# A change to a kernel

A Trainium2 kernel in Tile. Each change is traced through the code before it is run; then its result is given, and at the end why.

## The inputs

From the reference program:

~~~python
D_MODEL = 2048
BATCH = 1
SEQ = 512
DEPTH = 1
GRID_W = 64
CTX_LEN = 256
EPS = 1e-6
NEG_INF = -1e30
CONV_CH = D_MODEL // 4
CONV_K = 31
NA_HEADS = 16
NA_HD = D_MODEL // 32
NA_DIM = NA_HEADS * NA_HD
NA_KH_MAX = 8
NA_KW = 16
NA_QB = 16
NA_KB = 32
HG_HEADS = 4
HG_DK = D_MODEL // 16
HG_DV = HG_DK
HG_DIM = HG_HEADS * HG_DK
HG_CHUNK = 64
MIX_DIM = CONV_CH + NA_DIM + HG_DIM
OFF_NA = 2 * CONV_CH
OFF_HG = OFF_NA + 3 * NA_DIM
IN_DIM = OFF_HG + 5 * HG_DIM
N_GROUPS = 4
EXP_PER_GROUP = 8
N_EXPERTS = N_GROUPS * EXP_PER_GROUP
TOP_K = 2
D_EXPERT = D_MODEL // 4
MOE_BLOCK = 128
kernel_name = "hybrid_conv_natten_hgrn2_hmoe_dit"
_drawn_inputs = setup_inputs
def setup_inputs(seed: int = 0) -> dict:
    key = jax.random.key(seed)
    ks = jax.random.split(key, 26)
    f32 = jnp.float32
    D = D_MODEL
    inv = D ** -0.5
    def nrm(k, shape, s):
        return jax.random.normal(k, shape, f32) * s
    return {
        "x": nrm(ks[0], (BATCH, SEQ, D), 1.0),
        "c": nrm(ks[1], (BATCH, D), 1.0),
        "ctx": nrm(ks[2], (BATCH, CTX_LEN, D), 1.0),
        "c_ctx": nrm(ks[3], (D,), 1.0),
        "w_ada": nrm(ks[4], (DEPTH, D, 6 * D), 0.5 * inv),
        "b_ada": nrm(ks[5], (DEPTH, 6 * D), 0.02),
        "g_mix": 1.0 + nrm(ks[6], (DEPTH, D), 0.02),
        "g_ffn": 1.0 + nrm(ks[7], (DEPTH, D), 0.02),
        "w_in": nrm(ks[8], (DEPTH, D, IN_DIM), inv),
        "conv_w": nrm(ks[9], (DEPTH, CONV_K, CONV_CH), CONV_K ** -0.5),
        "conv_b": nrm(ks[10], (DEPTH, CONV_CH), 0.02),
        "conv_ln_g": 1.0 + nrm(ks[11], (DEPTH, CONV_CH), 0.02),
        "conv_ln_b": nrm(ks[12], (DEPTH, CONV_CH), 0.02),
        "na_rpb": nrm(ks[13], (DEPTH, NA_HEADS, 2 * NA_KH_MAX - 1, 2 * NA_KW - 1), 0.1),
        "hgrn_lb": nrm(ks[14], (DEPTH, 2, HG_DIM), 0.5),
        "hgrn_norm_g": 1.0 + nrm(ks[15], (DEPTH, HG_DIM), 0.02),
        "w_out": nrm(ks[16], (DEPTH, MIX_DIM, D), MIX_DIM ** -0.5),
        "w_router_group": nrm(ks[17], (DEPTH, D, N_GROUPS), inv),
        "b_router_group": nrm(ks[18], (DEPTH, N_GROUPS), 0.01),
        "w_router_expert": nrm(ks[19], (DEPTH, D, N_EXPERTS), inv),
        "b_router_expert": nrm(ks[20], (DEPTH, N_EXPERTS), 0.01),
        "w_exp_gate": nrm(ks[21], (DEPTH, N_EXPERTS, D, D_EXPERT), inv),
        "w_exp_up": nrm(ks[22], (DEPTH, N_EXPERTS, D, D_EXPERT), inv),
        "w_exp_down": nrm(ks[23], (DEPTH, N_EXPERTS, D_EXPERT, D), D_EXPERT ** -0.5),
        "g_final": 1.0 + nrm(ks[24], (D,), 0.02),
    }
def setup_inputs(seed=0):
    import zlib
    import numpy as np
    out = dict(_drawn_inputs(seed))
    spreads = {}
    factors = {'ctx': 2.679,
     'b_ada': 2.992,
     'g_mix': 8.0,
     'g_ffn': 4.912,
     'conv_b': 33.758,
     'conv_ln_g': 24.355,
     'conv_ln_b': 23.146,
     'na_rpb': 8.0,
     'hgrn_norm_g': 8.0,
     'b_router_group': 7.736,
     'b_router_expert': 8.0,
     'g_final': 8.318}
    for name, (base, spread) in spreads.items():
        noise = np.random.default_rng([zlib.crc32(name.encode()), seed]).standard_normal(out[name].shape)
        drawn = base * np.exp(spread * noise) if base else spread * noise
        out[name] = jnp.asarray(drawn.astype(out[name].dtype))
    for name, factor in factors.items():
        out[name] = (out[name] * factor).astype(out[name].dtype)
    return out
~~~

## The kernel

This version passes the check below. Parts that the changes do not touch are left out, as marked.

~~~python
from collections import deque
from contextlib import ExitStack
import concourse.bass as bass
import concourse.tile as tile
from concourse import mybir
from concourse._compat import with_exitstack
F32 = mybir.dt.float32
F32R = mybir.dt.float32r
BF16 = mybir.dt.bfloat16
U8 = mybir.dt.uint8
AF = mybir.ActivationFunctionType
ALU = mybir.AluOpType
AX = mybir.AxisListType
PSUM = bass.MemoryType.PSUM
P = 128
D = 2048
KT = D // P
T = 512
L = 256
S = T + L
ROWS = 8
CK = 31
HC = 4
NHEAD = 16
NE = 32
NL = 4 + NE
CAP = 64
EPS = 1e-6
RUN = 265
AHEAD = 20
NSTART = 6
LEAD = 2
SUMS = (3, 6, 9)
BUDGET, ATTN, MOST = 0.7, 1.0, 3
NW = 6
SPLITS = {0: (4,), 1: (5,), 2: (6, 7), 4: (8,), 5: (9,), 6: (10, 11), 8: (12,), 9: (13,), 10: (14,), 11: (15,)}
STEPS = (0, 3, 3, 2, 2, 1, 1, 1, 1, 1, 1, 0, 0)
FIRST = (6, 4, 4, 2)
BOTH = ("k", "v", "zf", "zb", "i")
HEAD = ("zf", "zb", "i", "hq", "g")
MIX_ORDER = [0, 1, 2, 3, 12, 13, 14, 15, 4, 5, 6, 7, 8, 9, 10, 11]
@with_exitstack
def hybrid_block_kernel(ctx: ExitStack, tc: tile.TileContext, I, out):
# ... lines 44 to 46 left out
    const = ctx.enter_context(tc.tile_pool(name="const", bufs=1))
    psum = ctx.enter_context(tc.tile_pool(name="psum", bufs=4, space=PSUM))
    def mmbank(name):
        return psum.tile([P, 512], F32, name=name, tag="mm")
    def bank(name):
        return psum.tile([P, 512], F32, name=name, tag="bg")
    s_work, s_x = (ctx.enter_context(ExitStack()) for _ in range(2))
    slab = ctx.enter_context(tc.tile_pool(name="slab", bufs=1))
    work = s_work.enter_context(tc.tile_pool(name="work", bufs=1))
    xpool = s_x.enter_context(tc.tile_pool(name="xpool", bufs=1, side="right"))
    vec = work.tile([P, I["vec"].shape[1]], F32, name="vec")
    nc.sync.dma_start(vec, I["vec"])
    cf = const.tile([P, 256], F32, name="cf")
    nc.sync.dma_start(cf, I["cf"])
    onesc = work.tile([P, P], F32, name="onesc")
    nc.gpsimd.memset(onesc, 1.0 / 512)
    ident = cf[:, 0:128]
    ones = cf[:, 128:256]
    c_in = vec[:, 0:32].rearrange("p (k t) -> p k t", t=2)
    b_ada = vec[:, 32:128]
    g_mix = vec[:, 128:144]
    g_ffn = vec[:, 144:160]
# ... lines 69 to 74 left out
    strips = vec[:, 302:306]
    sc = work.tile([P, KT, 2], F32, name="sc")
    nc.scalar.activation(sc, c_in, AF.Silu)
    mods = const.tile([P, 6, KT, 2], F32, name="mods")
    warm = const.tile([P, 1], F32, name="warm")
    def table(f):
        nc.scalar.activation(warm, ones[:, 0:1], f)
    table(AF.Ln)
    def rsqrt_newton(dst, v, r):
        nc.vector.scalar_tensor_tensor(v, v, -0.5, r, op0=ALU.mult, op1=ALU.mult)
        nc.vector.tensor_mul(v, v, r)
        nc.vector.scalar_tensor_tensor(dst, v, 1.5, r, op0=ALU.add, op1=ALU.mult)
    def t2(name, dtype=F32, shape=None):
        return work.tile(shape or [P, 512], dtype, name=name, tag="t2", bufs=27)
    def t1(name, dtype=F32, shape=None):
        return work.tile(shape or [P, 256], dtype, name=name, tag="t1", bufs=7)
    def raw(name, shape=None):
        return slab.tile(shape or [P, 512], F32, name=name, tag="raw", bufs=6)
    def small(name, w=1):
        return work.tile([P, w], F32, name=name, tag=f"s{w}", bufs=8)
    def split_tiles(n):
        return [slab.tile([P, n], F32R, name=name, tag=name, bufs=2) for name in ("wh", "wl")]
    def split(w, n=512, scale=None):
        wh, wl = split_tiles(n)
        if scale:
            nc.scalar.mul(wh, w, scale)
            nc.vector.scalar_tensor_tensor(wl, w, scale, wh.bitcast(F32), op0=ALU.mult, op1=ALU.subtract)
        else:
            nc.scalar.copy(wh, w)
            nc.vector.tensor_sub(wl, w, wh.bitcast(F32))
        return wh, wl
    cs = work.tile([P, KT, 32], F32, name="cs", tag="bias", bufs=2)
# ... lines 107 to 117 left out
    def head_load():
# ... lines 119 to 122 left out
        else:
            if q == 1:
                w = raw("w_ada")
            elif q in (0, 4):
                w = work.tile([P, 512], F32, name="w_ada", tag="kx", bufs=4)
# ... lines 128 to 131 left out
    def head_get(*key):
        while seq and (len(here) < AHEAD or key not in here):
            head_load()
        return here.pop(key)
# ... lines 136 to 145 left out
    xh = xpool.tile([P, KT, S], F32R, name="xh")
    xl = xpool.tile([P, KT, S], F32R, name="xl")
    def head_mm(k, q, acc):
        w = head_get("ada", k, q)
        for i in range(2):
            kt = 2 * q + i
            g = kt % 4
            nc.tensor.matmul(acc[32 * g:32 * g + 32, 0:256], cs[:, kt, :], w[:, 256 * i:256 * i + 256],
                             start=kt < 4, stop=kt >= KT - 4, tile_position=(0, 32 * g))
    def head_mods(k, a_s):
        pm = bank("pm")
        nc.tensor.matmul(pm[:, 0:2], a_s[:, 0:128], sel, start=True, stop=True)
        nc.tensor.matmul(pm[:, 2:4], a_s[:, 128:256], sel, start=True, stop=True)
        t = small("m2", 2)
        nc.vector.tensor_scalar(t, pm[:, 0:2], b_ada[:, 16 + k:17 + k], 1.0, op0=ALU.add, op1=ALU.add)
        nc.vector.tensor_scalar(mods[:, 1, k, :], pm[:, 2:4], b_ada[:, k:k + 1], None, op0=ALU.add)
        nc.vector.tensor_scalar(mods[:, 0, k, :], t, g_mix[:, k:k + 1], None, op0=ALU.mult)
    def modulated(k):
        x_t, a, b = xs[k], mods[:, 0, k, 0:1], mods[:, 1, k, 0:1]
        nc.scalar.activation(xh[:, k, 0:T], x_t, AF.Identity, bias=b, scale=a)
        nc.vector.tensor_scalar(x_t, x_t, a, b, op0=ALU.mult, op1=ALU.add)
        nc.vector.tensor_sub(xl[:, k, 0:T], x_t, xh[:, k, 0:T].bitcast(F32))
    def product(po, h, l, mh_, ml_, first, last):
        nc.tensor.matmul(po, h, mh_, start=first, stop=False)
        nc.tensor.matmul(po, h, ml_, start=False, stop=False)
        nc.tensor.matmul(po, l, mh_, start=False, stop=last)
    ps0 = {}
    wst = {}
    def start_product(k, u):
        if k == 0:
            ps0[u] = (mmbank if u < 4 else bank)(f"p_start{u}")
        wh, wl = wst[k, u // 3]
        sl = slice(128 * (u % 3), 128 * (u % 3) + 128)
        product(ps0[u], wh[:, sl], wl[:, sl], xh[:, k, 0:T], xl[:, k, 0:T], k == 0, k == KT - 1)
    def run(q, n):
        for _ in range(min(n, len(q))):
            q.popleft()()
# ... lines 183 to 188 left out
    def head_rows(k):
        acc = bank("acc")
        for q in range(8):
            head_mm(k, q, acc)
        a_s = t1("a_s")
        nc.scalar.copy(a_s, acc[:, 0:256])
        return a_s
    def head_tile(k):
        nc.vector.tensor_mul(xs[k], xs[k], rstd)
        for half in range(2):
            wst[k, half] = split(head_get("st", k, half)[:, 0:384], 384)
# ... lines 200 to 210 left out
    def context():
        acc = None
        for j, x_t in enumerate(xcs):
            sq = t2("sq", shape=[P, 2, L])
            nc.scalar.activation(sq, x_t, AF.Square)
            if j:
                nc.gpsimd.tensor_tensor(acc, acc, sq, op=ALU.add)
            else:
                acc = sq
            if j % 4 == 3:
                yield 0.1
        yield 0.1
        yield 0.0
        ssc = bank("ssc")
        for j in range(2):
            nc.tensor.matmul(ssc[:, 0:L], ones, acc[:, j], start=j == 0, stop=j == 1)
        v, r = t1("v1"), t1("r1")
        nc.vector.tensor_scalar(v, ssc[:, 0:L], 1.0 / D, EPS, op0=ALU.mult, op1=ALU.add)
        yield 0.3
        nc.scalar.activation(r, v, AF.Ln)
        nc.scalar.activation(r, r, AF.Exp, scale=-0.5)
        yield 0.1
        rsqrt_newton(r, v, r)
        yield 1.0
        rows = r[:, None, :].to_broadcast([P, 2, L])
        for j in range(LEAD + 8):
            if j < 8:
                nc.gpsimd.tensor_tensor(xcs[j], xcs[j], rows, op=ALU.mult)
            j -= LEAD
            if j < 0:
                continue
            for i in range(2):
                k, x_t = 2 * j + i, xcs[j][:, i]
                nc.scalar.activation(x_t, x_t, AF.Identity, bias=mods[:, 1, k, 1:2], scale=mods[:, 0, k, 1:2])
            h, l = (t[:, 2 * j:2 * j + 2, T:S] for t in (xh, xl))
            nc.scalar.copy(h, xcs[j])
            nc.gpsimd.tensor_tensor(l, xcs[j], h.bitcast(F32), op=ALU.subtract)
            yield 0.0
    cmask = work.tile([P, 3, 256], BF16, name="cmask")
    lmask = work.tile([P, 8, P], U8, name="lmask")
    for v in range(3):
        m = t1("cm")
        nc.sync.dma_start(m, I["cmask"][:, v])
        nc.gpsimd.tensor_copy(cmask[:, v], m)
    for v in range(0, 8, 4):
        m = t2("lm", shape=[P, 4, P])
        nc.sync.dma_start(m, I["lmask"][:, v:v + 4])
        nc.gpsimd.tensor_copy(lmask[:, v:v + 4], m)
    mix = {}
    taps = deque()
    stages = deque()
    mod_ops = deque()
    def step(n=1):
        cost, rest = 0.0, []
        for _ in range(n):
            while stages:
                try:
                    y = next(stages[0])
                    cost += y if isinstance(y, float) else 0.2
                    if callable(y):
                        cost += 0.8
                        rest.append(y)
                    break
                except StopIteration:
                    stages.popleft()
        return cost, rest
    def rest_of_mods():
        loads = deque()
        def load(j, kt):
            w = raw("w_ada2")
            nc.sync.dma_start(w, I["w_ada2"][j, :, kt])
            loads.append(w)
        seq = [(j, kt) for j in range(16) for kt in range(KT)]
        ahead = iter(seq)
        accs = {}
        def one(j, kt):
            nxt = next(ahead, None)
            if nxt:
                load(*nxt)
            if kt == 0:
                accs[j] = t2("m_acc")
                nc.vector.tensor_scalar(accs[j], loads.popleft(), sc[:, kt, 0:1], None, op0=ALU.mult)
            else:
                nc.vector.scalar_tensor_tensor(accs[j], loads.popleft(), sc[:, kt, 0:1], accs[j],
                                               op0=ALU.mult, op1=ALU.add)
        def total(j):
            a = accs.pop(j)
            sums = bank("sums")
            for i in range(4):
                nc.tensor.matmul(sums[32 * i:32 * i + 32, 0:128], ones[:, 0:32], a[:, cc(i)], start=True, stop=True,
                                 tile_position=(0, 32 * i))
            rows = t1("rows", shape=[P, 128])
            nc.scalar.copy(rows, sums[:, 0:128])
            yield
            pm = bank("pm")
            nc.tensor.matmul(pm[:, 0:4], rows, strips, start=True, stop=True)
            yield
            which, k0 = j // 4, 4 * (j % 4)
            m = mods[:, 2 + which, k0:k0 + 4, 0]
            nc.vector.tensor_tensor(m, pm[:, 0:4], b_ada[:, 32 + 16 * which + k0:36 + 16 * which + k0], op=ALU.add)
            if which == 2:
                nc.vector.tensor_scalar(m, m, 1.0, None, op0=ALU.add)
                nc.vector.tensor_mul(m, m, g_ffn[:, k0:k0 + 4])
        def first():
            load(*next(ahead))
            load(*next(ahead))
        mod_ops.append(first)
        sums = None
        for j, kt in seq:
            mod_ops.append(lambda j=j, kt=kt: one(j, kt))
            if j and kt in SUMS:
                mod_ops.append(sums)
            if kt == KT - 1:
                sums = lambda g=total(j): next(g, None)
        mod_ops.extend([sums] * 3)
    def conv_in(j, pa_, pg):
        hp = t2("hp")
        nc.scalar.activation(hp, pg, AF.Sigmoid)
        nc.vector.tensor_mul(hp, pa_, hp)
        mix[j] = t2(f"mix{j}")
        def tap(k):
            d = k - CK // 2
            if d == 0:
                nc.vector.tensor_scalar(mix[j], hp, conv_w[:, j, k:k + 1], conv_b[:, j:j + 1], op0=ALU.mult, op1=ALU.add)
                return
            o, i = slice(max(0, -d), T - max(0, d)), slice(max(0, d), T - max(0, -d))
            nc.vector.scalar_tensor_tensor(mix[j][:, o], hp[:, i], conv_w[:, j, k:k + 1], mix[j][:, o],
                                           op0=ALU.mult, op1=ALU.add)
        for k in [CK // 2] + [k for k in range(CK) if k != CK // 2]:
            taps.append(lambda k=k: tap(k))
    def conv_norm(calm):
        tot = t2("ctot")
        for j in range(3):
            nc.gpsimd.tensor_tensor(tot, mix[j + 1], tot if j else mix[0], op=ALU.add)
        yield
        yield
        mu = bank("mu")
        nc.tensor.matmul(mu, onesc, tot, start=True, stop=True)
        yield
        sqs = []
        for j in range(4):
            nc.vector.tensor_tensor(mix[j], mix[j], mu, op=ALU.subtract)
            sqs.append(t2("csq"))
            nc.scalar.activation(sqs[j], mix[j], AF.Square)
# ... lines 355 to 358 left out
        yield
        var = bank("var")
        nc.tensor.matmul(var, onesc, sqs[0], start=True, stop=True)
        yield
        v, r = t2("rs_v"), t2("rs_r")
        nc.vector.tensor_scalar(v, var, 1.0, EPS, op0=ALU.mult, op1=ALU.add)
        nc.scalar.activation(r, v, AF.Ln)
        yield
        nc.scalar.activation(r, r, AF.Exp, scale=-0.5)
# ... lines 368 to 377 left out
    def chunks(t):
        return t.rearrange("p (c t) -> p c t", t=P)
    def cc(c):
        return slice(128 * c, 128 * c + 128)
    def gate_of(pz, pzc):
        f, fc, k, kc = t2("f"), t1("fc"), t2("k"), t1("kc")
        nc.scalar.activation(f, pz, AF.Sigmoid)
        nc.scalar.activation(k, pz, AF.Sigmoid, scale=-1.0)
        nc.scalar.activation(fc, pzc[:, 0:L], AF.Sigmoid)
        nc.scalar.activation(kc, pzc[:, 0:L], AF.Sigmoid, scale=-1.0)
        return f, fc, k, kc
    def context_key(d, fc, kc):
        w = t1("wc")
        a, b = (w[:, L - 2::-1], fc[:, L - 1:0:-1]) if d == 0 else (w[:, 1:L], fc[:, 0:L - 1])
        e = L - 1 if d == 0 else 0
        nc.gpsimd.memset(w[:, e:e + 1], 1.0)
        nc.vector.tensor_tensor_scan(a, b, b, 1.0, op0=ALU.mult, op1=ALU.min)
        nc.vector.tensor_mul(w, w, kc)
        return w
    def gate_in(d, pz, pzc):
        f, fc, k, kc = gate_of(pz, pzc)
        return f, k, context_key(d, fc, kc)
    def copy_in(ps):
        v, vc = t2("iv"), t1("ivc")
        nc.scalar.copy(v, ps[0])
        nc.scalar.copy(vc, ps[1][:, 0:L])
        return v, vc
    def silu_in(pz, name):
        r = t2(name)
        nc.scalar.activation(r, pz, AF.Silu)
        return r
    def hgrn(h, z, vals, q, g):
# ... lines 410 to 414 left out
        A = t2("A")
        X, lv = {}, {}
        def end(d, m):
            return m - 1 if d == 0 else 0
# ... lines 419 to 434 left out
            def rest():
                for d in range(2):
                    n, f, e = near[d], 1 - near[d], end(d, m)
                    nc.vector.tensor_mul(v4(pp[d])[:, :, n], v4(pp[d])[:, :, n],
                                         v4(pp[d])[:, :, f, e:e + 1].to_broadcast(shp))
            return rest
        def products(b, keys, queries, other=0):
            for c in range(4):
                for j in range(2):
                    s_, t_ = 128 * c + 64 * j, 128 * c + 64 * (j ^ other)
                    nc.tensor.matmul(b[64 * j:64 * j + 64, t_:t_ + 64], keys[:, s_:s_ + 64], queries[:, t_:t_ + 64],
                                     start=True, stop=True, tile_position=(0, 64 * j))
        def quarter(t, j, i):
            return t[64 * j:64 * j + 64, :, 64 * i:64 * i + 64]
        def take(b, l):
            for j in range(2):
                if l == 6:
                    nc.scalar.copy(quarter(chunks(A), j, 1 - j), quarter(chunks(b), j, 1 - j))
                    continue
                mk = quarter(lmask, j, j)[:, l:l + 1].to_broadcast([64, 4, 64])
                to, new = quarter(chunks(A), j, j), quarter(chunks(b), j, j)
                if l == 0:
                    nc.vector.tensor_tensor(to, new, mk, op=ALU.mult)
                else:
                    nc.vector.copy_predicated(to, mk, new)
        def level_mm(l):
            b = lv[l] = bank("lv")
            products(b, *X.pop(l), l == 6)
        def level_take(l):
            take(lv.pop(l), l)
# ... lines 465 to 489 left out
        order = ((0, 1, 2, 3), (3, 2, 1, 0))
# ... lines 491 to 509 left out
        S_ = []
        for d in range(2):
            S_.append(work.tile([P, P], F32, name="S0", tag="st", bufs=4))
# ... lines 513 to 515 left out
        for n in range(4):
# ... lines 517 to 524 left out
            if n < 3:
                for d in range(2):
                    c = order[d][n]
                    s1 = work.tile([P, P], F32, name="S1", tag="st", bufs=4)
# ... lines 529 to 552 left out
    def by_unit(t):
        return t.rearrange("p (r u c) -> p u r c", r=ROWS, c=8)
    def units(t):
        return t.rearrange("p (u r c) -> p u r c", r=ROWS, c=8)
    def bias_of(h):
# ... lines 558 to 563 left out
        B = work.tile([P, 4, 256], F32, name="bias", tag="bias", bufs=2)
# ... lines 565 to 569 left out
        return B
    def pair_of(t, first, second, n=256):
        return bass.AP(tensor=t.tensor, offset=t.offset + first, ap=[list(t.ap[0]), [second - first, 2], [1, n]])
    HALF = (slice(0, 64), slice(64, 128))
    def keys_in(ps):
        kx = [work.tile([P, S], F32R, name="kx", tag="kx", bufs=4) for _ in range(2)]
        kl, klc = t2("kl", F32R), t1("klc", F32R)
        for h, hs in enumerate(HALF):
            nc.scalar.copy(units(kx[h][hs, 0:T]), by_unit(ps[0][hs]))
            nc.scalar.copy(kx[h][hs, T:S], ps[1][hs, 0:L])
            nc.vector.tensor_tensor(units(kl[hs]), by_unit(ps[0][hs]), units(kx[h][hs, 0:T].bitcast(F32)), op=ALU.subtract)
            nc.vector.tensor_tensor(klc[hs], ps[1][hs, 0:L], kx[h][hs, T:S].bitcast(F32), op=ALU.subtract)
        for h, hs in enumerate(HALF):
            nc.gpsimd.dma_start(kx[h][HALF[1 - h], 0:T], kl[hs])
            nc.gpsimd.dma_start(kx[h][HALF[1 - h], T:S], klc[hs])
        return kx
    def values_in(ps):
        t, c = t2("vT"), t1("vC")
        nc.scalar.copy(units(t), by_unit(ps[0]))
        nc.scalar.copy(c, ps[1][:, 0:L])
        return t, c
    def queries_in(ps):
        qx = [t2(f"qx{h}", F32R) for h in range(2)]
        ql = t2("ql", F32R)
        for h, hs in enumerate(HALF):
            nc.scalar.copy(units(qx[h][hs]), by_unit(ps[0][hs]))
            nc.gpsimd.dma_start(qx[h][HALF[1 - h]], qx[h][hs])
            nc.vector.tensor_tensor(units(ql[hs]), by_unit(ps[0][hs]), units(qx[h][hs].bitcast(F32)), op=ALU.subtract)
        return qx, ql
    def attention(p, kx, vv, qq):
        vT, vC = vv
        b = [bank(f"vt{i}") for i in range(3)]
        srcs = [vT[:, 64 * u:64 * u + 128] for u in range(7)] + [vC[:, 0:128], vC[:, 128:256]]
        for i, s_ in enumerate(srcs):
            nc.tensor.transpose(b[i // 4][:, cc(i % 4)], s_, ident)
        bias = [bias_of(2 * p + h) for h in range(2)]
        yield
        va_, vb_, vx = t2("va"), t2("vb"), t1("vx", shape=[P, 128])
        nc.vector.tensor_copy(va_, b[0])
        nc.scalar.copy(vb_, b[1])
        nc.vector.tensor_copy(vx, b[2][:, 0:128])
        vtile = [(va_, vb_, vx)[i // 4][:, cc(i % 4)] for i in range(9)]
        while "q" not in qq:
            yield
        yield
        qx, ql = qq["q"]
        o = None
        U0 = (0, 1, 3, 4)
        sS, sums, ptS = {}, {}, {}
        for n in range(7):
            j = n - 3
            if j >= 0:
                if o is None:
                    o = bank("o")
                for t in range(4):
                    vt = vtile[U0[j] + 2 * t] if t < 2 else vtile[5 + t]
                    for h, hs in enumerate(HALF):
                        nc.tensor.matmul(o[hs, cc(j)], vt[:, hs], ptS[j, h][:, cc(t)], start=t == 0, stop=t == 3,
                                         tile_position=(0, 64 * h))
            j = n - 1
            if 0 <= j < 4:
                for h in range(2):
                    rs = small("rs")
                    nc.vector.reciprocal(rs, sums[j, h])
                    nc.scalar.mul(sS[j, h], sS[j, h], rs)
            if n < 4:
                for h, hs in enumerate(HALF):
                    s_ps = bank("sc")
                    u = 64 * U0[n]
                    nc.tensor.matmul(s_ps, qx[h][:, cc(n)], pair_of(kx[h], u, T), start=True, stop=False)
                    nc.tensor.matmul(s_ps, ql[hs, cc(n)], pair_of(kx[h][hs], u, T), start=False, stop=True)
                    s_ = sS[n, h] = t2("s")
                    nm, sm = small("nm"), small("sm")
                    v = (0, 1, 1, 2)[n]
                    nc.vector.tensor_tensor_reduce(s_.rearrange("p (a b) -> p a b", a=2),
                                                   s_ps.rearrange("p (a b) -> p a b", a=2),
                                                   pair_of(bias[h], 256 * v, 768), -1.0, 3.0e38,
                                                   op0=ALU.add, op1=ALU.min, accum_out=nm)
                    nc.scalar.activation(s_, s_, AF.Exp, bias=nm, scale=-1.0, accum_out=sm)
                    sums[n, h] = sm
            j = n - 2
            if 0 <= j < 4:
                for h in range(2):
# ... lines 653 to 656 left out
                    if h:
                        nc.scalar.copy(x, pt)
                    else:
                        nc.vector.tensor_copy(x, pt)
            yield ATTN
        mix[4 + p] = t2(f"mix{4 + p}")
        nc.vector.tensor_copy(by_unit(mix[4 + p]), units(o))
        yield
    order = unit_order()
    jobs = deque()
    got = {}
    count = {"conv": 0, "h": 0, "p": 0}
    def finish(n, ps):
        if n == "a":
            got["a"] = ps[0]
        elif n == "gate":
            conv_in(count["conv"], got["a"], ps[0])
            count["conv"] += 1
        elif n in ("zf", "zb"):
            got[n] = gate_in(int(n == "zb"), *ps)
        elif n == "i":
            got[n] = copy_in(ps)
# ... lines 679 to 688 left out
        if all(m in got for m in HEAD):
# ... lines 690 to 693 left out
    def add_tick(load, mm, scale=None):
        ticks.append((load, mm, scale))
# ... lines 696 to 700 left out
            def load(w, q=q):
                nc.sync.dma_start(w, I["w_in"][u - NSTART, :, 4 * q:4 * q + 4])
# ... lines 703 to 718 left out
    n_in = len(ticks)
    mh, ml, halves = {}, {}, {}
    ob, pl = {}, {}
    TWO = (slice(0, NL), slice(64, 64 + NL))
    waiting = deque()
    def out_tile(dt, po):
        xt = ob["xt"].pop(dt)
# ... lines 726 to 734 left out
        waiting.append((dt, xt))
        while waiting and (dt % 2 or dt == KT - 2):
            k, x_ = waiting.popleft()
            sl = TWO[k % 2]
            nc.tensor.matmul(pl["log"][sl], ob["wrs"][:, k], x_, start=k < 2, stop=k >= KT - 2,
                             tile_position=(0, sl.start))
        if dt == KT - 1:
            rows = pt.rearrange("p (t d) -> p t d", t=4)
            sqs = [ob["pool"].tile([P, P], F32, name="sq", tag="sq", bufs=4) for _ in range(4)]
# ... lines 744 to 754 left out
        for t in range(4):
            sq = ob["pool"].tile([P, P], F32, name="sq", tag="sq", bufs=4)
# ... lines 757 to 761 left out
    for dts in [range(4)] + [range(dt, dt + 1) for dt in range(4, KT - 4)] + [range(KT - 4, KT)]:
        for q in range(4):
            for dt in dts:
                def load(w, dt=dt, q=q):
                    nc.sync.dma_start(w, I["w_out"][dt, :, 4 * q:4 * q + 4])
                def mm(wh, wl, dt=dt, q=q):
                    if q == 0:
                        banks[dt] = mmbank("po")
                    po = banks[dt]
                    for i in range(4):
                        m = MIX_ORDER[4 * q + i]
                        product(po, wh[:, cc(i)], wl[:, cc(i)], mh[m], ml[m], q == 0 and i == 0, q == 3 and i == 3)
                    if q == 3:
                        jobs.append(lambda: stages.append(out_tile(dt, po)))
                add_tick(load, mm)
    loaded, parts = deque(), deque()
    pending = deque()
    def refill(n):
        while len(loaded) < n and pending:
            w = raw("w")
            pending.popleft()(w)
            loaded.append(w)
    def tick(beside):
        refill(3)
        if not parts:
            parts.append(split(loaded.popleft(), scale=ticks[0][2]))
            refill(3)
        load, mm, _ = ticks.popleft()
        if loaded:
            nxt = loaded.popleft()
            later = lambda: parts.append(split(nxt, scale=ticks[0][2]))
        else:
            later = lambda: None
        wh, wl = parts.popleft()
        later()
        n = len(jobs)
        mm(wh, wl)
        beside(n)
    for l, _, _ in ticks:
        pending.append(l)
    refill(3)
    parts.append(split(loaded.popleft()))
    xcs = []
    for k in range(0, KT, 2):
        xcs.append(t2(f"xc{k}", shape=[P, 2, L]))
        nc.sync.dma_start(xcs[-1], I["cT"][:, k:k + 2])
    for u in range(NSTART):
        finish(order[u][0], (ps0[u], None))
    rest_of_mods()
    normed, calm = [None], [False]
    ctx_steps = context()
    def beside_in(i, n):
        run(jobs, n)
        cost, rest = step(1)
        cost += next(ctx_steps, 0.0)
        spare = (3.9 if order[NSTART + i // 4][0] in BOTH else 2.6) - 0.6 - cost
        ops = max(0, int(spare / BUDGET))
        m = min(ops, (2 if i % 2 == 0 else 1) if taps else MOST)
        run(mod_ops, m)
        run(taps, ops - m)
        for f in rest:
            f()
        if not taps and normed[0] is None and count["conv"] == 4 and i > 20:
            normed[0] = conv_norm(lambda: calm[0])
        elif normed[0] and i % 2 == 0:
            calm[0] = order[NSTART + i // 4][0] == "q" and i % 4 == 2
            next(normed[0], None)
    for i in range(n_in):
        tick(lambda n: beside_in(i, n))
    s_x.close()
    xres = ctx.enter_context(tc.tile_pool(name="xres", bufs=1, side="right"))
    xr = xres.tile([P, 4, D], F32, name="xr", tag="x")
    mixs = ctx.enter_context(tc.tile_pool(name="mixs", bufs=1, side="right"))
    ga1, B2, A2, ga2 = (mods[:, i, :, 0] for i in (2, 3, 4, 5))
    def four(which, name, dtype=F32):
        return mixs.tile([P, 4, 512], dtype, name=name, tag=f"m{which}")
    def split_mix(*at):
        for n in at:
            q, m = n // 4, MIX_ORDER[n]
            if n % 4 == 0:
                halves[q] = [four(2 * q + j, "mx", F32R) for j in range(2)]
            mh[m], ml[m] = (t[:, n % 4] for t in halves[q])
            nc.scalar.copy(mh[m], mix[m])
            (nc.gpsimd if 4 <= n < 15 else nc.vector).tensor_tensor(ml[m], mix[m], mh[m].bitcast(F32), op=ALU.subtract)
    def open_out():
        s_work.close()
        kp = ob["keep"] = ctx.enter_context(tc.tile_pool(name="keep", bufs=1))
        iota = ob["iota"] = kp.tile([P, 516], F32, name="iota")
        nc.sync.dma_start(iota, I["iota"])
        ob["ga2b"] = kp.tile([P, D], F32, name="ga2b")
        ob["g_fin"] = kp.tile([P, KT], F32, name="g_fin")
        nc.sync.dma_start(ob["g_fin"], I["g_fin"])
        ob["s_w"] = ctx.enter_context(ExitStack())
        ob["wpool"] = ob["s_w"].enter_context(tc.tile_pool(name="wpool", bufs=NW))
        ob["s_ob"] = ctx.enter_context(ExitStack())
        p = ob["pool"] = ob["s_ob"].enter_context(tc.tile_pool(name="ob", bufs=1))
        ob["tri"] = p.tile([P, 2, P], BF16, name="tri")
        nc.gpsimd.memset(ob["tri"][:, 1], 1.0)
        ob["ssq"] = p.tile([P, 4, KT], F32, name="ssq")
        cl = ob["cl"] = p.tile([P, NL], F32, name="cl")
        ob["xt"] = {}
        wr = p.tile([P, KT, NL], F32, name="wr")
        nc.sync.dma_start(wr, I["w_r"])
        tri = p.tile([P, P], F32, name="tri32")
        nc.sync.dma_start(tri, I["tri"])
        nc.gpsimd.tensor_copy(ob["tri"][:, 0], tri)
        ob["rev"] = p.tile([P, NL], F32, name="rev")
        nc.sync.dma_start(ob["rev"], I["rev"])
        br = p.tile([P, NL], F32, name="br")
        nc.sync.dma_start(br, I["b_r"].to_broadcast([P, NL]))
        wrs = ob["wrs"] = p.tile([P, KT, NL], F32, name="wrs")
        nc.gpsimd.tensor_tensor(wrs, wr, A2[:, :, None].to_broadcast([P, KT, NL]), op=ALU.mult)
        nc.gpsimd.tensor_tensor(wr, wr, B2[:, :, None].to_broadcast([P, KT, NL]), op=ALU.mult)
        def constant():
            ws = p.tile([P, NL], F32, name="ws")
            nc.vector.tensor_reduce(ws, wr.rearrange("p k n -> p n k"), axis=AX.X, op=ALU.add)
            yield
            pcn = bank("pcn")
            nc.tensor.matmul(pcn[:, 0:NL], ones, ws, start=True, stop=True)
            nc.vector.tensor_tensor(cl, pcn[:, 0:NL], br, op=ALU.add)
            yield
        ob["constant"] = constant()
    def load_xt(dt):
        xt = ob["xt"][dt] = ob["pool"].tile([P, T], F32, name="xt", tag="xt", bufs=6)
        nc.sync.dma_start(xt, I["xT"][dt])
    def rows(t, k, n):
        return t[:, 0:2 * k * n // 512].rearrange("p a (b n) -> p (a b) n", n=n).rearrange("p (e k) n -> p e k n", e=2)
    wseq = deque()
    def add(name, e, k, nk, o, n):
        v = I[name][e:e + 2].rearrange("e (k p) n -> p e k n", p=P)
        wseq.append((nk, n, v[:, :, k:k + nk, o:o + n]))
# ... lines 893 to 911 left out
    def load_weights(n=1000):
        while places and wseq and n:
            n -= 1
            at = places.popleft()
            if at not in until or total - len(wseq) < until[at]:
                nk, c, v = wseq.popleft()
                if at == "w":
                    w = ob["wpool"].tile([P, 4, 512], F32, name="w", tag="w")
                elif at == "m":
                    w = moe.tile([P, 4, 512], F32, name="wm", tag="wm")
                else:
                    w = four(at, "w")
                w = rows(w, nk, c)
                for j in range(2):
                    nc.sync.dma_start(w[:, j], v[:, j])
                wtiles.append((w, at))
    def next_w():
        places.extend(used)
        used.clear()
        load_weights()
        w, at = wtiles.popleft()
        used.append(at)
        return w
    def beside_out(i, n):
        run(jobs, n)
        if i < 12:
            step(1)
            run(mod_ops, len(mod_ops))
            if i == 11:
                step(1000)
            split_mix(*SPLITS.get(i, ()))
            if i == 11:
                open_out()
        else:
            if i == 12:
                for dt in range(4):
                    load_xt(dt)
            if i >= 16 and i % 4 == 0:
                load_xt(i // 4)
            if i in (14, 15):
                next(ob["constant"])
            else:
                step(1)
            if i >= 16 and i % 4 == 2 and i < 16 + 4 * NW:
                load_weights(1)
            if i > 48 and i % 4 == 0:
                load_weights(2)
            if i == n_out - 2:
                table(AF.Sqrt)
                logs = ob["pool"].tile([P, T], F32, name="logs", tag="xt", bufs=6)
                adder = ob["pool"].tile([P, NL], F32, name="adder")
                nc.gpsimd.memset(logs, 0.0)
                nc.gpsimd.tensor_tensor(adder, ident[:, TWO[0]], ident[:, TWO[1]], op=ALU.add)
                ob["logs"] = logs, adder
    while taps:
        run(taps, 1)
    split_mix(*range(4))
    n_out = len(ticks)
    for i in range(n_out):
        tick(lambda n: beside_out(i, n))
    run(jobs, len(jobs))
    step(1000)
    keep, rt, iota, ga2b = ob["keep"], ob["pool"], ob["iota"], ob["ga2b"]
    def tiny(name, shape, dtype=F32, pool=None):
        return (pool or rt).tile([P] + shape, dtype, name=name)
    def rsqrt4(sums, new):
        v, r = new("q_v"), new("q_r")
        nc.vector.tensor_scalar(v, sums, 1.0 / D, EPS, op0=ALU.mult, op1=ALU.add)
        nc.scalar.activation(r, v, AF.Sqrt)
        nc.vector.reciprocal(r, r)
        return v, r
    def token_parts(n, engine=nc.vector):
        c, t = n // 4, n % 4
        x_ = xr[:, t, 512 * c:512 * c + 512]
        if ob["parts"]:
            h, l = ob["parts"][:, n % 2], ob["parts"][:, 2 + n % 2]
        elif n % 4 < 2:
            h, l = split_tiles(512)
        else:
            h, l = (slab.tile([P, 512], F32R, name="part", tag="raw", bufs=6) for _ in range(2))
        nc.scalar.copy(h, x_)
        engine.tensor_tensor(l, x_, h.bitcast(F32), op=ALU.subtract)
        return h, l
# ... lines 995 to 998 left out
    rst = keep.tile([P, 4], F32, name="rst")
# ... lines 1000 to 1003 left out
    held = [mmbank("held") for _ in range(4)]
    ga2_ = tiny("ga2", [KT])
    def gate_rows(a, b):
        if a:
            nc.scalar.copy(ga2_[:, a:b], ga2[:, a:b])
        for k in range(a, b):
            nc.tensor.matmul(held[k // 4][:, cc(k % 4)], (ga2_ if a else ga2)[:, k:k + 1].to_broadcast([P, P]), ident,
                             start=True, stop=True)
# ... lines 1012 to 1018 left out
    def bc(ap, n):
        return ap[:, :, None].to_broadcast([P, 4, n])
    def by_group(ap):
        return ap.rearrange("p t (g e) -> p t g e", g=4)
    def over(ap):
        return ap[:, :, :, None].to_broadcast([P, 4, 4, 8])
# ... lines 1025 to 1065 left out
    place = keep.tile([P, 4, NE], F32, name="place")
    nc.vector.scalar_tensor_tensor(place, pp[:, 0:4 * NE].rearrange("p (t e) -> p t e", t=4), 1.0, take,
                                   op0=ALU.add, op1=ALU.mult)
    aux = keep.tile([P, 4, 1 + NE], F32, name="aux")
    def weights():
        gs, den = tiny("gs", [4], pool=keep), tiny("den", [4, 4], pool=keep)
        nc.vector.tensor_reduce(gs, eg, axis=AX.X, op=ALU.add)
        nc.vector.tensor_scalar(den, e2, 1.0, None, op0=ALU.add)
        nc.vector.tensor_tensor(den, den, bc(gs, 4), op=ALU.mult)
        nc.vector.reciprocal(den, den)
        nc.vector.tensor_tensor(den, den, gh, op=ALU.mult)
        nc.vector.tensor_tensor(by_group(oh2), by_group(oh2), over(e2), op=ALU.mult)
        nc.vector.tensor_tensor(oh1, oh1, oh2, op=ALU.add)
        nc.vector.tensor_tensor(by_group(aux[:, :, 1:]), by_group(oh1), over(den), op=ALU.mult)
        nc.vector.tensor_copy(aux[:, :, 0], iota[:, 512:516])
    ob["s_ob"].close()
    s_moe = ctx.enter_context(ExitStack())
    moe = s_moe.enter_context(tc.tile_pool(name="moe", bufs=1))
    places.append("m")
    turn = deque([held[0], held[1]])
    def prod():
        turn.rotate()
        return turn[0]
    def gather(g):
        oh = moe.tile([P, 4, 4, CAP], F32R, name="oh", tag="oh", bufs=1)
# ... lines 1091 to 1094 left out
        hs = []
# ... lines 1096 to 1100 left out
        for n in range(16):
# ... lines 1102 to 1115 left out
            if n == 3:
# ... lines 1117 to 1120 left out
                norm = moe.tile([P, 256], F32, name="norm", tag="norm", bufs=1)
                nc.scalar.copy(norm, pr[:, 0:256])
            if t == 3:
                for i in range(4):
                    k = 4 * c + i
                    h = moe.tile([P, 256], F32, name="hg", tag="hg", bufs=16)
# ... lines 1127 to 1132 left out
    fs = keep.tile([P, 4, 5], F32, name="fs")
    def square(t, i, x):
        nc.scalar.activation(raw("fsq")[:, 0:x.shape[1]], x, AF.Square, accum_out=fs[:, t, i:i + 1])
    def gather_next(g):
        nonlocal coming, slots
        coming = gather(g)
        slots = next(coming)
        steps(STEPS[0])
    def steps(n):
        for _ in range(n):
            next(coming)
    def combine(oht, c, o, n, hl, last=False, ts=range(4)):
        x = xf.get(c)
        if x is None:
# ... lines 1147 to 1156 left out
    def expert_pair(e, oh, hs):
# ... lines 1158 to 1161 left out
        for name in ("w1", "w3"):
# ... lines 1163 to 1179 left out
            if name == "w1":
# ... lines 1181 to 1188 left out
                tw = moe.tile([P, 2], F32, name="tw", tag="tw", bufs=2)
# ... lines 1190 to 1194 left out
                oht = slab.tile([P, T], F32R, name="oht", tag="raw", bufs=6)
# ... lines 1196 to 1202 left out
        at = slab.tile([P, 512], F32, name="at", tag="raw", bufs=6)
        nc.scalar.copy(at, pt)
        def down(c, o, n):
            pd = prod()
            w, nk = None, 0
            for f in range(4):
                if w is None or f - f0 == w.shape[2]:
                    w, f0 = next_w(), f
                for j in range(2):
                    nc.tensor.matmul(pd[64 * j:64 * j + 64, 0:n], at[:, 128 * f + 64 * j:128 * f + 64 * j + 64],
                                     w[:, j, f - f0], start=f == 0, stop=f == 3, tile_position=(0, 64 * j))
            return pd[:, 0:n]
        def scaled(pd, c, o, n):
            ys = raw("ys")[:, 0:n]
            nc.vector.scalar_tensor_tensor(ys, pd, tw[:, 1:2], ga2b[:, 512 * c + o:512 * c + o + n], op0=ALU.mult, op1=ALU.mult)
            return ys
# ... lines 1219 to 1228 left out
        before = lambda ts: None
# ... lines 1230 to 1243 left out
    def gain(a, b):
        for k in range(4 * a, 4 * b):
            nc.tensor.matmul(gf[k // 4][:, cc(k % 4)], ob["g_fin"][:, k:k + 1].to_broadcast([P, P]), ident, start=True, stop=True)
    coming = gather(0)
    slots = next(coming)
    any_i = keep.tile([1, 1], mybir.dt.int32, name="any_i")
    def overflow():
        far = raw("far", [P, 4, NE])
        nc.vector.tensor_scalar(far, place, float(CAP), None, op0=ALU.is_gt)
        any_p = keep.tile([P, 1], F32, name="any_p")
        nc.vector.tensor_reduce(any_p, far.rearrange("p t e -> p (t e)"), axis=AX.X, op=ALU.max)
        yield
        pn = bank("pn")
        nc.tensor.transpose(pn[0:1, 0:P], any_p, ident)
        any_f = keep.tile([1, 1], F32, name="any_f")
        nc.vector.tensor_reduce(any_f, pn[0:1, 0:P], axis=AX.X, op=ALU.max)
        nc.vector.tensor_copy(any_i, any_f)
        yield
    def gate():
        for q in (2, 3):
            nc.scalar.copy(ga2b[:, 512 * q:512 * q + 512], held[q])
# ... lines 1265 to 1273 left out
    fin = keep.tile([P, 4, 4], F32, name="fin")
    def final():
        nc.vector.tensor_reduce(fin[:, 0], fs, axis=AX.X, op=ALU.add)
        rsqrt_newton(fin[:, 3], *rsqrt4(fin[:, 0], lambda n: fin[:, 1 if n == "q_v" else 2]))
# ... lines 1278 to 1282 left out
    ov = s_ov.enter_context(tc.tile_pool(name="ov", bufs=1))
    def big(shape, name):
        return ov.tile([P] + shape, F32, name=name, tag="big", bufs=2)
    with tc.If(flag > 0):
        far = ov.tile([P, 4, NE], F32, name="far")
        nc.vector.tensor_scalar(far, place, float(CAP), None, op0=ALU.is_gt)
        nc.vector.tensor_tensor(far, far, aux[:, :, 1:], op=ALU.mult)
        hT = ov.tile([P, KT, T], F32, name="hT")
# ... lines 1291 to 1297 left out
        ce = ov.tile([P, 1], F32, name="ce")
        nc.vector.memset(ce, 0.0)
        with tc.For_i(0, NE, 1) as e:
            here_ = ov.tile([P, NE], F32, name="here")
            nc.vector.tensor_scalar(here_, iota[:, 0:NE], ce, None, op0=ALU.is_equal)
            nc.vector.tensor_scalar(ce, ce, 1.0, None, op0=ALU.add)
            pick = ov.tile([P, 4, NE], F32, name="pick")
            nc.vector.tensor_tensor(pick, far, here_[:, None, :].to_broadcast([P, 4, NE]), op=ALU.mult)
            we = ov.tile([P, 4], F32, name="we")
# ... lines 1307 to 1346 left out
    last = ctx.enter_context(tc.tile_pool(name="last", bufs=4))
    for t in range(4):
        o_ = last.tile([P, D], F32, name="o", tag="o")
# ... lines 1350 to 1355 left out
def constants():
# ... lines 1357 to 1381 left out
    rev = np.tile(np.concatenate([np.arange(4, 0, -1), np.tile(np.arange(8, 0, -1), 4)]), (P, 1)).astype(np.float32)
# ... lines 1383 to 1386 left out
    def tiles(v):
        return np.ascontiguousarray(v.reshape(-1, P).T)
    r["xT"] = np.ascontiguousarray(i["x"][0].T.reshape(KT, P, T))
    r["cT"] = np.ascontiguousarray(i["ctx"][0].T.reshape(KT, P, L).transpose(1, 0, 2))
    strips = np.zeros((P, 6), np.float32)
# ... lines 1392 to 1403 left out
    order = unit_order()
# ... lines 1405 to 1413 left out
def unit_order():
    conv = [u for j in range(4) for u in (("a", j), ("gate", 4 + j))]
    head = [[("zf", 40 + h), ("zb", 44 + h), ("i", 36 + h), ("hq", 32 + h), ("g", 48 + h)] for h in range(HC)]
    o = conv[:6] + head[0][3:4] + conv[6:] + head[0][4:] + head[0][:3]
    for h in range(1, HC):
        o += head[h]
    for p in range(8):
        o += [("k", 16 + p), ("v", 24 + p), ("q", 8 + p)]
    return o
_INS = ["x", "c", "ctx", "c_ctx", "w_ada", "b_ada", "g_mix", "g_ffn", "w_in", "conv_w", "conv_b", "conv_ln_g",
        "conv_ln_b", "na_rpb", "hgrn_lb", "hgrn_norm_g", "w_out", "w_router_group", "b_router_group",
        "w_router_expert", "b_router_expert", "w_exp_gate", "w_exp_up", "w_exp_down", "g_final"]
_OUTS = [((1, T, D), "float32")]
def kernel(**inputs):
# ... lines 1428 to 1435 left out
    aps = {n: nc.dram_tensor(n, a.shape, _mybir.dt.from_np(a.dtype), kind="ExternalInput").ap()
           for n, a in arrays.items()}
    shape, dtype = _OUTS[0]
    o = nc.dram_tensor("out_0_dram", shape, _mybir.dt.from_np(_np.dtype(dtype)), kind="ExternalOutput").ap()
# ... lines 1440 to 1444 left out
~~~

## The check

Each version is built for the chip and then run in the instruction-level simulator with its race detector on. The run must end, and the outputs must be finite and agree with the reference within bounds. A version can fail by a data race, a semaphore race, a deadlock, NaN or inf, wrong values, a read of memory that it has not written, or a refusal by the build. The simulator fills memory that was never written with NaN and refuses most reads of bytes that still belong to an earlier tile. Tile gives a tile its slot at its first write; tiles of one tag take their slots in the order in which the code first writes them, while other ready work may be reordered; a deadlock over slots is found when the kernel is built.

## Change 1, to the kernel above

~~~diff
--- before.py
+++ after.py
@@ -31,7 +31,9 @@
 NSTART = 6
 LEAD = 2
 SUMS = (3, 6, 9)
-BUDGET, ATTN, MOST = 0.7, 1.0, 3
+TICK, TICK2, SPLIT, OP, MOST = 2.75, 4.15, 0.85, 0.95, 3
+STEP, LEVEL, ATTN = 0.3, 3.0, -0.7
+JOB = {"gate": 0.7, "zf": 1.4, "zb": 1.4, "k": 2.2, "q": 1.4}
 NW = 6
 SPLITS = {0: (4,), 1: (5,), 2: (6, 7), 4: (8,), 5: (9,), 6: (10, 11), 8: (12,), 9: (13,), 10: (14,), 11: (15,)}
 STEPS = (0, 3, 3, 2, 2, 1, 1, 1, 1, 1, 1, 0, 0)
@@ -256,19 +258,22 @@
         m = t2("lm", shape=[P, 4, P])
         nc.sync.dma_start(m, I["lmask"][:, v:v + 4])
         nc.gpsimd.tensor_copy(lmask[:, v:v + 4], m)
+    lastc = const.tile([P, KT + KT + 4], F32, name="lastc")
+    nc.gpsimd.tensor_copy(lastc[:, 0:KT], sc[:, :, 0])
+    nc.gpsimd.tensor_copy(lastc[:, KT:2 * KT], b_ada[:, 80:96])
+    nc.gpsimd.tensor_copy(lastc[:, 2 * KT:], strips)
     mix = {}
     taps = deque()
     stages = deque()
-    mod_ops = deque()
+    mod_ops, late_ops = deque(), deque()
     def step(n=1):
         cost, rest = 0.0, []
         for _ in range(n):
             while stages:
                 try:
                     y = next(stages[0])
-                    cost += y if isinstance(y, float) else 0.2
+                    cost += y if isinstance(y, float) else LEVEL if callable(y) else STEP
                     if callable(y):
-                        cost += 0.8
                         rest.append(y)
                     break
                 except StopIteration:
@@ -287,11 +292,12 @@
             nxt = next(ahead, None)
             if nxt:
                 load(*nxt)
+            s = sc[:, kt, 0:1] if j < 12 else lastc[:, kt:kt + 1]
             if kt == 0:
-                accs[j] = t2("m_acc")
-                nc.vector.tensor_scalar(accs[j], loads.popleft(), sc[:, kt, 0:1], None, op0=ALU.mult)
+                accs[j] = t2("m_acc") if j < 12 else ob["pool"].tile([P, 512], F32, name="m_acc", tag="m_acc", bufs=2)
+                nc.vector.tensor_scalar(accs[j], loads.popleft(), s, None, op0=ALU.mult)
             else:
-                nc.vector.scalar_tensor_tensor(accs[j], loads.popleft(), sc[:, kt, 0:1], accs[j],
+                nc.vector.scalar_tensor_tensor(accs[j], loads.popleft(), s, accs[j],
                                                op0=ALU.mult, op1=ALU.add)
         def total(j):
             a = accs.pop(j)
@@ -299,15 +305,18 @@
             for i in range(4):
                 nc.tensor.matmul(sums[32 * i:32 * i + 32, 0:128], ones[:, 0:32], a[:, cc(i)], start=True, stop=True,
                                  tile_position=(0, 32 * i))
-            rows = t1("rows", shape=[P, 128])
+            rows = t1("rows", shape=[P, 128]) if j < 12 else ob["pool"].tile([P, 128], F32, name="rows", tag="rows")
             nc.scalar.copy(rows, sums[:, 0:128])
             yield
             pm = bank("pm")
-            nc.tensor.matmul(pm[:, 0:4], rows, strips, start=True, stop=True)
+            nc.tensor.matmul(pm[:, 0:4], rows, strips if j < 12 else lastc[:, 2 * KT:], start=True, stop=True)
+            cols = small("cols", 4) if j < 12 else ob["pool"].tile([P, 4], F32, name="cols", tag="cols")
+            nc.scalar.copy(cols, pm[:, 0:4])
             yield
             which, k0 = j // 4, 4 * (j % 4)
             m = mods[:, 2 + which, k0:k0 + 4, 0]
-            nc.vector.tensor_tensor(m, pm[:, 0:4], b_ada[:, 32 + 16 * which + k0:36 + 16 * which + k0], op=ALU.add)
+            b = b_ada[:, 32 + 16 * which + k0:36 + 16 * which + k0] if j < 12 else lastc[:, KT + k0:KT + k0 + 4]
+            nc.vector.tensor_tensor(m, cols, b, op=ALU.add)
             if which == 2:
                 nc.vector.tensor_scalar(m, m, 1.0, None, op0=ALU.add)
                 nc.vector.tensor_mul(m, m, g_ffn[:, k0:k0 + 4])
@@ -317,12 +326,14 @@
         mod_ops.append(first)
         sums = None
         for j, kt in seq:
-            mod_ops.append(lambda j=j, kt=kt: one(j, kt))
-            if j and kt in SUMS:
-                mod_ops.append(sums)
+            ops = mod_ops if j < 12 else late_ops
+            ops.append(lambda j=j, kt=kt: one(j, kt))
+            if j % 12 and kt in SUMS:
+                ops.append(sums)
             if kt == KT - 1:
                 sums = lambda g=total(j): next(g, None)
-        mod_ops.extend([sums] * 3)
+                if j in (11, 15):
+                    ops.extend([sums] * 3)
     def conv_in(j, pa_, pg):
         hp = t2("hp")
         nc.scalar.activation(hp, pg, AF.Sigmoid)
@@ -344,8 +355,9 @@
             nc.gpsimd.tensor_tensor(tot, mix[j + 1], tot if j else mix[0], op=ALU.add)
         yield
         yield
-        mu = bank("mu")
-        nc.tensor.matmul(mu, onesc, tot, start=True, stop=True)
+        pmu, mu = bank("mu"), t2("cmu")
+        nc.tensor.matmul(pmu, onesc, tot, start=True, stop=True)
+        nc.scalar.copy(mu, pmu)
         yield
         sqs = []
         for j in range(4):
@@ -359,9 +371,10 @@
         yield
         var = bank("var")
         nc.tensor.matmul(var, onesc, sqs[0], start=True, stop=True)
-        yield
         v, r = t2("rs_v"), t2("rs_r")
-        nc.vector.tensor_scalar(v, var, 1.0, EPS, op0=ALU.mult, op1=ALU.add)
+        nc.scalar.copy(v, var)
+        yield
+        nc.vector.tensor_scalar(v, v, 1.0, EPS, op0=ALU.mult, op1=ALU.add)
         nc.scalar.activation(r, v, AF.Ln)
         yield
         nc.scalar.activation(r, r, AF.Exp, scale=-0.5)
@@ -633,11 +646,13 @@
                     nc.vector.reciprocal(rs, sums[j, h])
                     nc.scalar.mul(sS[j, h], sS[j, h], rs)
             if n < 4:
+                u = 64 * U0[n]
+                scs = [bank("sc") for _ in HALF]
+                for h in range(2):
+                    nc.tensor.matmul(scs[h], qx[h][:, cc(n)], pair_of(kx[h], u, T), start=True, stop=False)
                 for h, hs in enumerate(HALF):
-                    s_ps = bank("sc")
-                    u = 64 * U0[n]
-                    nc.tensor.matmul(s_ps, qx[h][:, cc(n)], pair_of(kx[h], u, T), start=True, stop=False)
-                    nc.tensor.matmul(s_ps, ql[hs, cc(n)], pair_of(kx[h][hs], u, T), start=False, stop=True)
+                    nc.tensor.matmul(scs[h], ql[hs, cc(n)], pair_of(kx[h][hs], u, T), start=False, stop=True)
+                for h, s_ps in enumerate(scs):
                     s_ = sS[n, h] = t2("s")
                     nm, sm = small("nm"), small("sm")
                     v = (0, 1, 1, 2)[n]
@@ -810,15 +825,24 @@
     rest_of_mods()
     normed, calm = [None], [False]
     ctx_steps = context()
+    room = [0.0]
     def beside_in(i, n):
         run(jobs, n)
         cost, rest = step(1)
         cost += next(ctx_steps, 0.0)
-        spare = (3.9 if order[NSTART + i // 4][0] in BOTH else 2.6) - 0.6 - cost
-        ops = max(0, int(spare / BUDGET))
-        m = min(ops, (2 if i % 2 == 0 else 1) if taps else MOST)
+        if n:
+            cost += JOB.get(order[NSTART + (i - 1) // 4][0], 0.0)
+        room[0] = min(room[0], 0.0) + (TICK2 if order[NSTART + i // 4][0] in BOTH else TICK) - SPLIT - cost
+        ops = max(0, int(room[0] / OP + 0.5))
+        if i >= n_in - 8:
+            ops = max(ops, -(-len(mod_ops) // (n_in - i)))
+        if taps:
+            m = ops // 2
+            run(taps, ops - m)
+        else:
+            m = ops = min(ops, MOST)
         run(mod_ops, m)
-        run(taps, ops - m)
+        room[0] -= OP * ops
         for f in rest:
             f()
         if not taps and normed[0] is None and count["conv"] == 4 and i > 20:
@@ -948,6 +972,7 @@
                     load_xt(dt)
             if i >= 16 and i % 4 == 0:
                 load_xt(i // 4)
+            run(late_ops, 1 if i % 3 == 0 else 2)
             if i in (14, 15):
                 next(ob["constant"])
             else:
~~~

### Trace

1. The diff, in order.
 - Constants: pacing numbers; `BUDGET` goes.
 - `lastc`: `const`, [128, 36], 144 bytes per partition, written by three GpSimd copies.
 - `mod_ops` splits off `late_ops`; `step` changes its costs.
 - `one`: for j >= 12 the scalar comes from `lastc`, and `m_acc` from `ob["pool"]` (bufs=2).
 - `total`: `rows` and a new `cols` ([128, 4]) from `work` or `ob["pool"]`; `pm` is copied out before the yield.
 - Sequence: j < 12 goes to `mod_ops`, the rest to `late_ops`; three closing calls after j = 11 and j = 15.
 - `conv_norm`: `mu` is copied to a `t2` tile `cmu`, and `var` to `v`.
 - `attention`: two `sc` banks at once, their matmuls interleaved.
 - `beside_in`: a new budget. `beside_out`: `late_ops` run from i = 12.

2. `lastc` contents. `b_ada = vec[:, 32:128]` is 96 wide. For j >= 12, `which` = 3 and the old slice began at 32+48+k0 = 80+k0, with k0 in {0,4,8,12}. `lastc[:, KT:2*KT]` copies `b_ada[:, 80:96]`, so `KT + k0` names the same column. `strips` is 4 wide and `lastc[:, 2*KT:]` is columns 32 to 35. `sc[:, :, 0]` gives column kt. `sc` is written by the Silu activation, and `vec` by the first DMA, both earlier. All operands are SBUF, so GpSimd may read them.

3. Do late operations touch `work` after `s_work.close()` in `open_out` (i = 11)? `late_ops` run only in the else branch, i >= 12. There `s`, `strips`, `b`, `rows`, `cols` and `accs` all take the non-`work` arm; `ones` is in `cf` (const), `mods` is const, and `loads` come from `slab`. `g_ffn` is read only for `which == 2`, which is j 8..11. The conditional expressions do not evaluate the other arm. No stale read remains.

4. Generator calls. `total` has two yields and a tail, so it needs three calls.
 - j = 1..11: at kt 3, 6, 9 the `sums` of j-1 is appended, so total(0)..total(10) each get three; `ops.extend([sums]*3)` at j = 11 serves total(11).
 - j = 12: 12 % 12 = 0, none, and total(11) is already finished.
 - j = 13..15 serve 12..14, and j = 15 closes itself.
 - `accs.pop(j)` runs at the first call, after that j's kt = 15. This matches.

5. Are mods complete when read? `mod_ops` holds 1+192+33+3 = 229 entries. Whatever remains is drained at i = 0 by `run(mod_ops, len(mod_ops))`, before `open_out` reads `A2` and `B2` at i = 11. `late_ops` holds 64+9+3 = 76. The loop i = 12..63 has 18 multiples of 3 and 34 others: 18+68 = 86 calls. i = 12..56 gives 75, and i = 57 the last. The printed readers of `ga2` sit in `gate_rows`, defined after the loop, and `s_ob.close()` comes later still. Complete in time.

6. Raw slots (bufs=6). `ahead` is shared, so the last `one` with j = 11 has already issued (12,0) and (12,1), which stay live through out ticks 0..11. Beside them `refill(3)` keeps at most 3 `w`: 5 slots. In a late tick `loaded` holds 2 after the pop; `one` first loads a third w_ada2 (5) and then consumes the oldest. Each waiting tile's reader comes earlier in the code than the tile that would need its slot. `split` of the popped `w` precedes `beside`. No cycle in the printed users; out_tile is partly left out.

7. `ob["pool"]` reuse. `m_acc` has bufs=2; total(12) is first called after j = 13, kt = 3, so accumulators 12 and 13 overlap. 14 starts after total(12) read its tile at j = 13. `rows` and `cols` have one slot each: each reader (`pm` matmul, the add into `m`) is traced before the next j's write.

8. Space. Input phase, bytes: const 1024+768+32+160 = 1984; slab 12288+8192 = 20480; visible work: vec about 1248, onesc 512, sc 128, bias 8192, t2 55296, t1 7168, kx 12288, st 2048, s1/s2/s4 768, masks 2560, which is 90208; xh and xl 98304. Sum 210976 against about 208 KiB, under 2 KB free, with the change's 416 already in the sum. Out phase: growth 4096+512+32 = 4640. Visible: const and slab 22464, keep about 11.7 K, wpool 49152, right side 98304, ob about 21 K plus 4640: near 207.3 K. Some 5.7 K remains for the routing tiles, which are left out, so this total cannot be closed. It is the open doubt.

9. Does `cmu` raise the `t2` peak? `tot`'s last reader is the `pmu` matmul, and the copy that first writes `cmu` follows it: one out, one in. In the loop, `csq[3]` is first written after the j = 3 subtract, the last read of `cmu`. So csq0..2 with `cmu` is four tiles, equal to the old four csq. `v` is written after `sqs[0]`'s last read, and `r` gets its slot only at Ln. No new slot cycle here. The subtract now reads SBUF, legal for VectorE.

10. Attention banks. `scs` takes two of four `bg` banks while `o` holds one; the fourth serves `pt`. Group h = 0 stays open while `scs[1]` starts. Would that start clear group 0's bits? The Trainium skill's PSUM page limits the clearing to the bank written, and these are two tiles of one bank each, so each second matmul still adds onto its first product. The readers (`tensor_tensor_reduce`) follow both stops. `u` and the operands are unchanged. `pm`, `mu` and `var` are now left in the step that fills them, which shortens bank holding.

11. Pacing. Can `conv_norm` miss its window? There are 124 taps over n_in = 184 ticks. A plain tick gives int(1.6/0.95+0.5) = 2 operations, so 1 tap; a BOTH tick gives 3, so 2 taps. Level ticks (cost 3.0) give 0 and carry a deficit. Estimated: about 30 taps by i = 28, some 15 per 20 hgrn ticks, so about 47 left at i = 88. Attention steps (-0.7) give 3 to 5 operations with 1 to 3 taps, ending near i = 115 to 125. `q` units recur every 12 ticks, enough for `calm` and the rest. At i = 0, n = 0 and the `(i - 1)` index is unused. Each `hp` is released only by queued taps already ahead in code; early taps go faster than before, and the hgrn stretch slower. A `t2` cycle from a longer held `hp` looks unlikely, though the hgrn body is partly left out.

12. Tap and mod order within each queue is unchanged, so the accumulations `mix[j]` and `accs[j]` keep their order. Moving `tensor_scalar` for `v` to an in-place SBUF form gives the same value.

13. Weighing. No printed line gives a wrong value, a stale read or an unordered access. The riskiest new access is the late operations' use of `sc`, `b_ada` and `strips` data after `work` closes; the `lastc` copies and the `j < 12` conditionals close it. Residual risks are the out-phase space sum and `t2` slots under the new pacing. The forecast is a pass.

Verdict before the run: it passes the check (chance of passing: 80 in 100).

### Result

The version passed the check. It also gave the right result on a Trainium2 chip.

## Why change 1 passed

A near version deadlocked:

~~~text
DeadlockException: Deadlock detected!
Tile w_6698 (needed by I-6699, InstDMACopy from kernel.py::713) is waiting for a slot of tag 'raw' of pool 'slab' (bufs=6); all of that tag's slots are held by w_6565, w_6629, w_ada2_6619, w_ada2_6624, w_ada2_6692, w_ada2_6695.
Tile sc_6663 (needed by I-6665, InstMatmult from kernel.py::648) is waiting for a slot of tag 'bg' of pool 'psum' (bufs=4); all of that tag's slots are held by mu_6627, o_6647, pm_6622, sc_6662.
If the tiles on a line above must be live at the same time, raise bufs= for their tag or give some of them another tag.
  line 1461, in kernel: with _tile.TileContext(nc) as tc:
~~~

From that version to this one:

~~~diff
--- before.py
+++ after.py
@@ -311,9 +311,11 @@
             pm = bank("pm")
             nc.tensor.matmul(pm[:, 0:4], rows, strips if j < 12 else lastc[:, 2 * KT:], start=True, stop=True)
+            cols = small("cols", 4) if j < 12 else ob["pool"].tile([P, 4], F32, name="cols", tag="cols")
+            nc.scalar.copy(cols, pm[:, 0:4])
             yield
             which, k0 = j // 4, 4 * (j % 4)
             m = mods[:, 2 + which, k0:k0 + 4, 0]
             b = b_ada[:, 32 + 16 * which + k0:36 + 16 * which + k0] if j < 12 else lastc[:, KT + k0:KT + k0 + 4]
-            nc.vector.tensor_tensor(m, pm[:, 0:4], b, op=ALU.add)
+            nc.vector.tensor_tensor(m, cols, b, op=ALU.add)
             if which == 2:
                 nc.vector.tensor_scalar(m, m, 1.0, None, op0=ALU.add)
@@ -354,6 +356,7 @@
         yield
         yield
-        mu = bank("mu")
-        nc.tensor.matmul(mu, onesc, tot, start=True, stop=True)
+        pmu, mu = bank("mu"), t2("cmu")
+        nc.tensor.matmul(pmu, onesc, tot, start=True, stop=True)
+        nc.scalar.copy(mu, pmu)
         yield
         sqs = []
@@ -369,7 +372,8 @@
         var = bank("var")
         nc.tensor.matmul(var, onesc, sqs[0], start=True, stop=True)
-        yield
         v, r = t2("rs_v"), t2("rs_r")
-        nc.vector.tensor_scalar(v, var, 1.0, EPS, op0=ALU.mult, op1=ALU.add)
+        nc.scalar.copy(v, var)
+        yield
+        nc.vector.tensor_scalar(v, v, 1.0, EPS, op0=ALU.mult, op1=ALU.add)
         nc.scalar.activation(r, v, AF.Ln)
         yield
~~~

The tightest place is the four-slot `bg` tag. Attention now opens both score banks together (`scs = [bank("sc") for _ in HALF]`) while `o` stays live. Both score banks must be filled before the reductions that read them, so only one of the four banks is left for a conv, modulation or `pt` tile.

The near version's message lists the holders that block `sc_6663`: `mu_6627`, `o_6647`, `pm_6622` and `sc_6662`. There `mu` was read by the subtracts only from the next `conv_norm` step on, one per step, and `pm` by the add only at the next `sums` call. Both readers came after a yield, so attention's allocations could fall between. The raw line has `w_6698` waiting behind four `w_ada2` tiles and two `w` tiles; the message does not name the chain.

In this version `nc.scalar.copy(mu, pmu)` and `nc.scalar.copy(cols, pm[:, 0:4])` stand before the yield. The late readers use SBUF tiles, and each bank's last reader is traced beside its matmul, ahead of attention's next request. The rule that a tile waits for a slot of its tag, and that a cycle of such waits is refused at build, comes from the message and the check's description.

The trace in hindsight. The forecast was right. Step 10 holds the deciding line, "now left in the step that fills them", but never counts `mu`, `pm`, `o` and one `sc` as four banks. Step 13 calls the `lastc` reads riskiest instead, so the real risk was closed only in passing.

Step 11 is false three times. "About 30 taps by i = 28": the 16 plain ticks run 1 tap each, and the 12 BOTH ticks run 2 each except the two that carry a `zf` or `zb` job and run 1, so the count is 16 + 22 = 38. "3 to 5 operations with 1 to 3 taps": with cost -0.7 the room is at most 4.15 - 0.85 + 0.7 = 4.0, so at most 4 operations and 2 taps. "Level ticks (cost 3.0) give 0 and carry a deficit": in a BOTH tick with no other cost, 3.3 - 3.0 = 0.3 leaves none.

The result settles step 8's open out-phase space and step 11's `t2` doubt. Steps 8 and 11 leaned on left-out lines and estimates.

To carry over. When a change makes one stage hold more banks of a shared PSUM tag at once, count every tile of that tag whose last reader stands after a yield in the stages interleaved with it, and look for a copy to SBUF before that yield.
